# Two-layer transformer trunk with latent attention, spatial gating, pooling and gated FFN

A Trainium2 kernel in Tile, and a series of changes to it. Each change is traced through the code, then its result is given.

The kernel keeps a 1024 by 1024 activation in SBUF as sixteen `xt` tiles, eight feature blocks for each of two 512-token halves, and runs two layers over it. In each layer every half passes through latent attention, a spatial gating unit and a pooling mixer, whose results `out_half` projects back into `xt`; `ffn` then serves both halves in six groups of hidden blocks. Weights arrive by DMA on the sync queue, and those that `split_w` loads are split into a high and a low `F32R` part, so that `mm3` can form each of their products from three matmuls; Scalar does activations and copies, Vector most elementwise work, and GpSimd the power in `rsqrt`. PSUM is divided into four `mm` banks, two `s`, one `t` and one `o`. The semaphore waits between accesses to a tile come from its recorded reads and writes, and each tag's slots are handed out in code order and given back after a tile's last access.

## The inputs

The reference program's inputs, by name, type and shape:

~~~text
x: float32 [1, 1024, 1024]
positions: int32 [1, 1024]
g_mix_norm: float32 [2, 1024]
w_in: float32 [2, 1024, 1184]
g_q_lat: float32 [2, 256]
w_q_up: float32 [2, 256, 384]
g_kv_lat: float32 [2, 128]
w_kv_up: float32 [2, 128, 768]
g_q_head: float32 [2, 96]
g_k_head: float32 [2, 96]
g_sgu_v: float32 [2, 256]
w_spatial: float32 [2, 4, 128, 128]
b_spatial: float32 [2, 4, 128]
w_pool: float32 [2, 4, 64, 64]
pool_scale: float32 [2, 256]
g_out_mla: float32 [2, 512]
g_out_sgu: float32 [2, 256]
g_out_pool: float32 [2, 256]
w_out: float32 [2, 1024, 1024]
g_ffn_norm: float32 [2, 1024]
w_gate: float32 [2, 1024, 2816]
w_up: float32 [2, 1024, 2816]
w_down: float32 [2, 2816, 1024]
~~~

## The kernel

This version passes the check below.

~~~python
import math
from contextlib import ExitStack
import numpy as np
import concourse.bass as bass
import concourse.tile as tile
from concourse import mybir
from concourse._compat import with_exitstack
F32 = mybir.dt.float32
F32R = mybir.dt.float32r
I32 = mybir.dt.int32
AF = mybir.ActivationFunctionType
ALU = mybir.AluOpType
AX = mybir.AxisListType
PSUM = bass.MemoryType.PSUM
P = 128
L = 2
T = 1024
D = 1024
NK = D // P
TH = 512
NH = 4
QK = 96
NOPE = 64
ROPE = 32
VH = 128
FT = 22
GROUPS = [2, 4, 4, 4, 4, 4]
EPS = 1e-6
SCALE = 1.0 / math.sqrt(QK)
NEG = -3.0e38
C_MIX, C_FFN, C_OUT, C_LAT, C_Q, C_K, C_B, C_PS = 0, 8, 16, 24, 27, 28, 29, 33
NCOL = 35
def _pieces(n):
    from fractions import Fraction
    pi = Fraction(314159265358979323846264338327950288419716939937510582097494459230781640628620899, 10 ** 80)
    v = 1 / (2 * pi)
    out = []
    for _ in range(n):
        e = math.floor(math.log2(float(v)))
        q = Fraction(2) ** (e - 11)
        c = (v // q) * q
        out.append(float(c))
        v -= c
    return out
TURN = _pieces(5)
INV_FREQ = (1.0 / (np.float32(10000.0) ** (np.arange(16, dtype=np.float32) / np.float32(16)))).astype(np.float32)
MAGIC = 1.5 * 2.0 ** 23
@with_exitstack
def trunk_kernel(ctx, tc, xin, pos, cols, w1, w2, w3, wq, wkv, gsgu, grope, wsp, wpl, wo, wg, wu, wd2, wd4,
                 ident_in, keep_in, caus_in, invf_in, cnt_in, out):
    nc = tc.nc
    V, S, G, PE = nc.vector, nc.scalar, nc.gpsimd, nc.tensor
    def pool(name, bufs, **kw):
        return ctx.enter_context(tc.tile_pool(name=name, bufs=bufs, **kw))
    cst = pool("cst", 1)
    sb = pool("sb", 1)
    mmp = pool("mmp", 4, space=PSUM)
    sp = pool("sp", 2, space=PSUM)
    tp = pool("tp", 1, space=PSUM)
    op = pool("op", 1, space=PSUM)
    cnt = [0]
    def nm(s):
        cnt[0] += 1
        return f"{s}{cnt[0]}"
    def sbt(tag, shape, bufs, dt=F32):
        return sb.tile([P] + list(shape), dt, tag=tag, bufs=bufs, name=nm(tag))
    def big(shape=(2, 512), dt=F32):
        return sbt("xin", shape, 16, dt)
    def kvact(shape=(2, 512), dt=F32):
        return sbt("kv", shape, 10, dt)
    def two():
        return sbt("two", (512,), 3)
    def tmp3(shape):
        return sbt("tmp3", shape, 2)
    def small(n=8):
        return sbt("sm", (8,), 24)[:, :n]
    def mm():
        return mmp.tile([P, 512], F32, tag="mm", name=nm("mm"))
    def tb():
        return tp.tile([P, 512], F32, tag="t", name=nm("t"))
    def const(shape, src, name, dt=F32):
        t = cst.tile([P] + list(shape), dt, tag=name, name=name)
        nc.sync.dma_start(t, src)
        return t
    xt = {}
    for hf in range(2):
        for k in range(NK):
            xt[hf, k] = cst.tile([P, TH], F32, tag=f"x{hf}_{k}", name=f"x{hf}_{k}")
    col = []
    for l in range(L):
        col.append(const((NCOL,), cols[l], f"col{l}"))
    for k in range(NK):
        nc.sync.dma_start(xt[0, k], xin[k, 0])
        if k == 0:
            pass
    ident = const((P,), ident_in, "ident")
    for k in range(NK):
        nc.scalar.dma_start(xt[1, k], xin[k, 1])
    caus = const((P,), caus_in, "caus")
    keep = const((P,), keep_in, "keep")
    cntt = const((2, 16), cnt_in, "cntt")
    invf = const((16,), invf_in, "invf")
    post = const((8,), pos, "post", I32)
    half = cst.tile([P, 8], F32, tag="half", name="half")
    V.memset(half, -0.5)
    cosT = cst.tile([P, 8, 16], F32, tag="cosT", name="cosT")
    sinT = cst.tile([P, 8, 16], F32, tag="sinT", name="sinT")
    halo = cst.tile([P, 2, 16], F32, tag="halo", name="halo")
    def rsqrt(t, n):
        G.tensor_tensor(t, t, half[:, :n], op=ALU.pow)
    def split_w(dram, n):
        raw = sbt("wraw", (512,), 3)
        nc.sync.dma_start(raw[:, :n], dram)
        hl = sbt("whl", (2, 512), 4, F32R)
        S.copy(hl[:, 0, :n], raw[:, :n])
        V.tensor_tensor(hl[:, 1, :n], raw[:, :n], hl[:, 0, :n].bitcast(F32), op=ALU.subtract)
        return hl
    def split_scaled(hl, src, g):
        S.activation(hl[:, 0, :], src, AF.Copy, scale=g)
        V.scalar_tensor_tensor(hl[:, 1, :], src, g, hl[:, 0, :].bitcast(F32), op0=ALU.mult, op1=ALU.subtract)
    def mm3(ps, a, b, asl, bsl, first, last):
        PE.matmul(ps, lhsT=a[:, 0, asl], rhs=b[:, 0, bsl], start=first, stop=False)
        PE.matmul(ps, lhsT=a[:, 0, asl], rhs=b[:, 1, bsl], start=False, stop=False)
        PE.matmul(ps, lhsT=a[:, 1, asl], rhs=b[:, 0, bsl], start=False, stop=last)
    def sumsq(acc, src, first):
        if first:
            S.activation(acc, src, AF.Square)
        else:
            q = two()
            S.activation(q, src, AF.Square)
            V.tensor_add(acc, acc, q)
    def col_stats(acc, n):
        t = tb()
        for j in range(4):
            PE.transpose(t[:, j * P:(j + 1) * P], acc[:, j * P:(j + 1) * P], ident)
        r = small(4)
        V.reduce_sum(r, t.rearrange("p (j f) -> p j f", j=4), axis=AX.X)
        V.tensor_scalar(r, r, 1.0 / n, EPS, op0=ALU.mult, op1=ALU.add)
        rsqrt(r, 4)
        return r
    def row_bcast(r):
        t = tb()
        for j in range(4):
            PE.transpose(t[:, j * P:(j + 1) * P], r[:, j:j + 1].to_broadcast([P, P]), ident)
        o = sbt("rrow", (512,), 2)
        S.copy(o, t)
        return o
    def rope_tables():
        ang = two()[:, :128].rearrange("p (a b) -> p a b", a=8)
        pf = small(8)
        V.tensor_copy(pf, post)
        V.tensor_tensor(ang, pf.unsqueeze(2).to_broadcast([P, 8, 16]),
                        invf.unsqueeze(1).to_broadcast([P, 8, 16]), op=ALU.mult)
        ang = ang.rearrange("p a b -> p (a b)")
        ah = sbt("two", (512,), 3, F32R)
        V.tensor_copy(ah[:, :128], ang)
        ahf = ah[:, :128].bitcast(F32)
        V.tensor_tensor(ang, ang, ahf, op=ALU.subtract)
        pr = big((8, 128))
        rd = big((8, 128))
        tot = two()[:, :128]
        parts = [(ahf, c) for c in TURN[:4]] + [(ang, c) for c in TURN[:4]]
        for j, (a, c) in enumerate(parts):
            V.tensor_scalar(pr[:, j, :], a, c, None, op0=ALU.mult)
        def frac(p, r):
            V.tensor_scalar(r, p, MAGIC, None, op0=ALU.add)
            V.tensor_scalar(r, r, MAGIC, None, op0=ALU.subtract)
            V.tensor_tensor(p, p, r, op=ALU.subtract)
        frac(pr, rd)
        frac(pr, rd)
        V.reduce_sum(tot, pr.rearrange("p j f -> p f j"), axis=AX.X)
        for a, c in ((ahf, TURN[4]), (ang, TURN[4])):
            V.scalar_tensor_tensor(tot, a, c, tot, op0=ALU.mult, op1=ALU.add)
        r = rd[:, 0, :]
        frac(tot, r)
        S.activation(sinT.rearrange("p a b -> p (a b)"), tot, AF.Sin, scale=6.283185)
        V.tensor_scalar(tot, tot, 0.25, None, op0=ALU.add)
        frac(tot, r)
        S.activation(cosT.rearrange("p a b -> p (a b)"), tot, AF.Sin, scale=6.283185)
    def layer_consts(l):
        w = {}
        w["wq"] = const((2, 384), wq[l], "wq")
        w["wkv"] = const((768,), wkv[l], "wkv")
        w["gsgu"] = const((256,), gsgu[l], "gsgu")
        w["grope"] = const((2, 32), grope[l], "grope")
        w["wpl"] = const((2, 128), wpl[l], "wpl")
        w["wsp"] = const((4, 128), wsp[l], "wsp")
        V.tensor_tensor(w["wsp"], w["wsp"], keep.unsqueeze(1).to_broadcast([P, 4, P]), op=ALU.mult)
        return w
    def gcol(l, base, k, n=P):
        return col[l][:n, base + k:base + k + 1]
    def zin(l, hf, k):
        hl = sbt("zi", (2, 512), 2, F32R)
        split_scaled(hl, xt[hf, k], gcol(l, C_MIX, k))
        return hl
    def z1(l, hf):
        acc = sbt("acc", (512,), 3)
        ps = []
        for k in range(NK):
            sumsq(acc, xt[hf, k], k == 0)
            a = zin(l, hf, k)
            w = split_w(w1[l, k], 416)
            for t in range(4):
                if k == 0:
                    ps.append(mm())
                mm3(ps[t][:, :416], a, w, slice(t * P, (t + 1) * P), slice(0, 416), k == 0, k == NK - 1)
        r = col_stats(acc, D)
        lats = []
        ss = small(8)
        for t in range(4):
            lat = sbt("lat", (416,), 4)
            S.copy(lat, ps[t][:, :416])
            q = two()
            S.activation(q[:, :256], lat[:, :256], AF.Square, accum_out=ss[:, t:t + 1])
            S.activation(q[:, 256:384], lat[:, 256:384], AF.Square, accum_out=ss[:, 4 + t:5 + t])
            lats.append(lat)
        c = small(8)
        r2 = small(4)
        V.tensor_tensor(r2, r, r, op=ALU.mult)
        V.scalar_tensor_tensor(c[:, 0:4], ss[:, 0:4], 1.0 / 256, r2, op0=ALU.mult, op1=ALU.mult)
        V.scalar_tensor_tensor(c[:, 4:8], ss[:, 4:8], 1.0 / 128, r2, op0=ALU.mult, op1=ALU.mult)
        V.tensor_scalar(c, c, EPS, None, op0=ALU.add)
        rsqrt(c, 8)
        V.tensor_tensor(c[:, 0:4], c[:, 0:4], r, op=ALU.mult)
        V.tensor_tensor(c[:, 4:8], c[:, 4:8], r, op=ALU.mult)
        return lats, r, c
    def mla_proj(l, hf, w, lats, r, c, kts, vts, qts):
        for t in range(4):
            lat = lats[t]
            qk = big((8, 96))
            V.tensor_scalar(qk[:, 4:8, 64:96], lat[:, 384:416].unsqueeze(1).to_broadcast([P, 4, 32]),
                            r[:, t:t + 1], None, op0=ALU.mult)
            S.activation(lat[:, 0:256], lat[:, 0:256], AF.Copy, scale=c[:, t:t + 1])
            S.activation(lat[:, 256:384], lat[:, 256:384], AF.Copy, scale=c[:, 4 + t:5 + t])
            tps = tb()
            for j in range(3):
                PE.transpose(tps[:, j * P:(j + 1) * P], lat[:, j * P:(j + 1) * P], ident)
            lt = tmp3((3, 128))
            V.tensor_tensor(lt, tps[:, :384].rearrange("p (a b) -> p a b", a=3),
                            col[l][:, C_LAT:C_LAT + 3].unsqueeze(2).to_broadcast([P, 3, P]), op=ALU.mult)
            pq = mm()
            PE.matmul(pq[:, :384], lhsT=lt[:, 0, :], rhs=w["wq"][:, 0, :], start=True, stop=False)
            PE.matmul(pq[:, :384], lhsT=lt[:, 1, :], rhs=w["wq"][:, 1, :], start=False, stop=True)
            S.copy(qk[:, 0:4, :].rearrange("p a b -> p (a b)"), pq[:, :384])
            pk = mm()
            PE.matmul(pk[:, :256], lhsT=lt[:, 2, :], rhs=w["wkv"][:, 0:256], start=True, stop=True)
            V.tensor_copy(qk[:, 4:8, 0:64], pk[:, :256].rearrange("p (a b) -> p a b", a=4))
            pv = mm()
            PE.matmul(pv, lhsT=lt[:, 2, :], rhs=w["wkv"][:, 256:768], start=True, stop=True)
            pair = hf * 2 + t // 2
            if t % 2 == 0:
                vts[pair] = kvact()
                kts[pair] = kvact((4, 256))
                qts[pair] = kvact((4, 256)) if hf == 0 else big((4, 256))
            S.copy(vts[pair][:, t % 2, :], pv)
            sq = tmp3((8, 96))
            S.activation(sq, qk, AF.Square)
            rs = small(8)
            V.reduce_sum(rs, sq, axis=AX.X)
            V.tensor_scalar(rs, rs, 1.0 / QK, EPS, op0=ALU.mult, op1=ALU.add)
            rsqrt(rs, 8)
            V.tensor_tensor(qk, qk, rs.unsqueeze(2).to_broadcast([P, 8, QK]), op=ALU.mult)
            xr = qk[:, :, 64:96]
            V.tensor_tensor(qk[:, 0:4, 64:96], qk[:, 0:4, 64:96],
                            w["grope"][:, 0:1, :].to_broadcast([P, 4, 32]), op=ALU.mult)
            V.tensor_tensor(qk[:, 4:8, 64:96], qk[:, 4:8, 64:96],
                            w["grope"][:, 1:2, :].to_broadcast([P, 4, 32]), op=ALU.mult)
            tt = hf * 4 + t
            rt = tmp3((3, 8, 32))
            cb = cosT[:, tt:tt + 1, :].to_broadcast([P, 8, 16])
            sb_ = sinT[:, tt:tt + 1, :].to_broadcast([P, 8, 16])
            V.tensor_tensor(rt[:, 0, :, 0:16], xr[:, :, 0:16], cb, op=ALU.mult)
            V.tensor_tensor(rt[:, 0, :, 16:32], xr[:, :, 16:32], cb, op=ALU.mult)
            V.tensor_tensor(rt[:, 1, :, 0:16], xr[:, :, 16:32], sb_, op=ALU.mult)
            V.tensor_tensor(rt[:, 1, :, 16:32], xr[:, :, 0:16], sb_, op=ALU.mult)
            V.tensor_tensor(xr[:, :, 0:16], rt[:, 0, :, 0:16], rt[:, 1, :, 0:16], op=ALU.subtract)
            V.tensor_tensor(xr[:, :, 16:32], rt[:, 0, :, 16:32], rt[:, 1, :, 16:32], op=ALU.add)
            for j, (dst, cc) in enumerate(((qts[pair], C_Q), (kts[pair], C_K))):
                tq = tb()
                for h in range(4):
                    PE.transpose(tq[:QK, h * P:(h + 1) * P], qk[:, 4 * j + h, :], ident)
                S.activation(dst[:QK, :, (t % 2) * P:(t % 2 + 1) * P],
                             tq[:QK].rearrange("p (a b) -> p a b", a=4), AF.Copy, scale=gcol(l, cc, 0, QK))
    def z2(l, hf):
        ps = []
        for k in range(NK):
            a = zin(l, hf, k)
            w = split_w(w2[l, k], 512)
            for t in range(4):
                if k == 0:
                    ps.append(mm())
                mm3(ps[t], a, w, slice(t * P, (t + 1) * P), slice(0, 512), k == 0, k == NK - 1)
        uvs = []
        for pr in range(2):
            uv = big((2, 512))
            for j in range(2):
                S.copy(uv[:, j, :], ps[2 * pr + j])
            uvs.append(uv)
        return uvs
    def sgu(l, hf, w, uvs, r, mix):
        ss = small(4)
        for t in range(4):
            q = two()
            S.activation(q[:, :256], uvs[t // 2][:, t % 2, 256:512], AF.Square, accum_out=ss[:, t:t + 1])
        c = small(4)
        V.tensor_tensor(c, r, r, op=ALU.mult)
        V.scalar_tensor_tensor(c, ss, 1.0 / 256, c, op0=ALU.mult, op1=ALU.mult)
        V.tensor_scalar(c, c, EPS, None, op0=ALU.add)
        rsqrt(c, 4)
        V.tensor_tensor(c, c, r, op=ALU.mult)
        sg = small(4)
        for pr in range(2):
            uv = uvs[pr]
            for j in range(2):
                t = 2 * pr + j
                V.scalar_tensor_tensor(uv[:, j, 256:512], uv[:, j, 256:512], c[:, t:t + 1], w["gsgu"],
                                       op0=ALU.mult, op1=ALU.mult)
            pz = mm()
            for h in range(4):
                PE.matmul(pz[:, h * P:(h + 1) * P], lhsT=w["wsp"][:, h, :],
                          rhs=uv[:, :, 256 + h * 64:256 + (h + 1) * 64], start=True, stop=True)
            zc = two()
            V.tensor_tensor(zc.rearrange("p (h x) -> p h x", h=4), pz.rearrange("p (h x) -> p h x", h=4),
                            col[l][:, C_B:C_B + 4].unsqueeze(2).to_broadcast([P, 4, P]), op=ALU.add)
            zv = zc.rearrange("p (h c x) -> p h c x", h=4, c=2)
            for j in range(2):
                t = 2 * pr + j
                u = uv[:, j, 0:256].rearrange("p (h x) -> p h x", h=4)
                V.scalar_tensor_tensor(u, zv[:, :, j, :], r[:, t:t + 1], u, op0=ALU.mult, op1=ALU.mult)
                S.activation(uv[:, j, 256:512], uv[:, j, 0:256], AF.Square, accum_out=sg[:, t:t + 1])
        V.tensor_scalar(sg, sg, 1.0 / 256, EPS, op0=ALU.mult, op1=ALU.add)
        rsqrt(sg, 4)
        for t in range(4):
            u = uvs[t // 2][:, t % 2, 0:256]
            V.tensor_scalar(u, u, sg[:, t:t + 1], None, op0=ALU.mult)
        for f in range(2):
            tps = tb()
            for t in range(4):
                PE.transpose(tps[:, t * P:(t + 1) * P], uvs[t // 2][:, t % 2, f * P:(f + 1) * P], ident)
            mix[4 + f] = big((2, 512), F32R)
            split_scaled(mix[4 + f], tps, gcol(l, C_OUT, 4 + f))
    def z3(l, hf, r):
        ps = [mm(), mm()]
        for k in range(NK):
            a = zin(l, hf, k)
            w = split_w(w3[l, k], 256)
            for f in range(2):
                mm3(ps[f], w, a, slice(f * P, (f + 1) * P), slice(0, 512), k == 0, k == NK - 1)
        rr = row_bcast(r)
        pins = []
        for f in range(2):
            pin = sbt("pin", (528,), 2)
            if hf == 0:
                V.memset(pin[:, 0:16], 0.0)
            else:
                V.tensor_copy(pin[:, 0:16], halo[:, f, :])
            V.tensor_tensor(pin[:, 16:528], ps[f], rr, op=ALU.mult)
            if hf == 0:
                V.tensor_copy(halo[:, f, :], pin[:, 512:528])
            pins.append(pin)
        return pins
    def pool_mix(l, hf, w, pins, mix):
        acc = sbt("acc", (512,), 3)
        for f in range(2):
            pin = pins[f]
            sums = tmp3((528,))
            more = tmp3((528,))
            V.tensor_add(sums[:, 1:528], pin[:, 1:528], pin[:, 0:527])
            if f == 0:
                V.tensor_add(more[64:128, 3:528], sums[64:128, 3:528], sums[64:128, 1:526])
            else:
                V.tensor_add(more[:, 3:528], sums[:, 3:528], sums[:, 1:526])
                V.tensor_add(sums[:, 7:528], more[:, 7:528], more[:, 3:524])
                V.tensor_add(more[64:128, 15:528], sums[64:128, 15:528], sums[64:128, 7:520])
            wins = ((2, 4), (8, 16))[f]
            o = 16
            if hf == 0:
                for src, lo in ((sums, 0), (more, 64)):
                    s16 = src[lo:lo + 64, 16:32]
                    V.tensor_tensor(s16, s16, cntt[lo:lo + 64, f, :], op=ALU.mult)
                    V.tensor_tensor(pin[lo:lo + 64, 16:32], s16, pin[lo:lo + 64, 16:32], op=ALU.subtract)
                o = 32
            for src, lo, win in ((sums, 0, wins[0]), (more, 64, wins[1])):
                V.scalar_tensor_tensor(pin[lo:lo + 64, o:528], src[lo:lo + 64, o:528], 1.0 / win,
                                       pin[lo:lo + 64, o:528], op0=ALU.mult, op1=ALU.subtract)
            py = mm()
            PE.matmul(py, lhsT=w["wpl"][:, f, :], rhs=pin[:, 16:528], start=True, stop=True)
            S.activation(pin[:, 16:528], py, AF.Copy, scale=gcol(l, C_PS, f))
            sumsq(acc, pin[:, 16:528], f == 0)
        rc = col_stats(acc, 256)
        rr = row_bcast(rc)
        for f in range(2):
            y = pins[f][:, 16:528]
            V.tensor_tensor(y, y, rr, op=ALU.mult)
            mix[6 + f] = big((2, 512), F32R)
            split_scaled(mix[6 + f], y, gcol(l, C_OUT, 6 + f))
    def attention(l, hf, kts, vts, qts, mix):
        acc = sbt("acc", (512,), 3)
        for h in range(4):
            po = op.tile([P, 512], F32, tag="o", name=nm("o"))
            for ii in range(4):
                i = hf * 4 + ii
                nk = (i + 1) * P
                nch = (nk + 511) // 512
                qT = qts[i // 2][:QK, h, (i % 2) * P:(i % 2 + 1) * P]
                nmx = small(2)
                ps = []
                for c in range(nch):
                    s = sp.tile([P, 512], F32, tag="s", name=nm("s"))
                    w = min(512, nk - c * 512)
                    for o in range(0, w, 256):
                        n = min(256, w - o)
                        PE.matmul(s[:, o:o + n], lhsT=qT, rhs=kts[(c * 512 + o) // 256][:QK, h, :n],
                                  start=True, stop=True)
                    if c == nch - 1:
                        V.tensor_tensor(s[:, w - P:w], s[:, w - P:w], caus, op=ALU.add)
                    V.tensor_reduce(nmx[:, c:c + 1], s[:, :w], axis=AX.X, op=ALU.max, negate=True)
                    ps.append((s, w))
                b = small(1)
                if nch == 2:
                    V.tensor_scalar(b, nmx[:, 0:1], nmx[:, 1:2], SCALE, op0=ALU.min, op1=ALU.mult)
                else:
                    V.tensor_scalar(b, nmx[:, 0:1], SCALE, None, op0=ALU.mult)
                p = big((1024,))
                sm = small(2)
                for c, (s, w) in enumerate(ps):
                    S.activation(p[:, c * 512:c * 512 + w], s[:, :w], AF.Exp, bias=b, scale=SCALE,
                                 accum_out=sm[:, c:c + 1])
                if nch == 2:
                    V.tensor_tensor(sm[:, 0:1], sm[:, 0:1], sm[:, 1:2], op=ALU.add)
                V.reciprocal(sm[:, 0:1], sm[:, 0:1])
                V.tensor_scalar(p[:, :nk], p[:, :nk], sm[:, 0:1], None, op0=ALU.mult)
                for j0 in range(0, i + 1, 4):
                    nj = min(4, i + 1 - j0)
                    tps = tb()
                    for j in range(nj):
                        PE.transpose(tps[:, j * P:(j + 1) * P], p[:, (j0 + j) * P:(j0 + j + 1) * P], ident)
                    pt = sbt("pt", (512,), 2)
                    if j0 == 0:
                        S.copy(pt[:, :nj * P], tps[:, :nj * P])
                    else:
                        V.tensor_copy(pt[:, :nj * P], tps[:, :nj * P])
                    for j in range(nj):
                        jj = j0 + j
                        PE.matmul(po[:, ii * P:(ii + 1) * P], lhsT=vts[jj // 2][:, jj % 2, h * P:(h + 1) * P],
                                  rhs=pt[:, j * P:(j + 1) * P], start=jj == 0, stop=jj == i)
            o = two()
            S.copy(o, po)
            sumsq(acc, o, h == 0)
            mix[h] = big((2, 512), F32R)
            split_scaled(mix[h], o, gcol(l, C_OUT, h))
        return row_bcast(col_stats(acc, 512))
    def out_half(l, hf, part, mix, rr=None, acc=None):
        k0 = 0 if part else 4
        for d in range(NK):
            w = split_w(wo[l, d, part], 512)
            ps = mm()
            for k in range(4):
                mm3(ps, w, mix[k0 + k], slice(k * P, (k + 1) * P), slice(0, 512), k == 0, k == 3)
            x = xt[hf, d]
            if rr is None:
                V.tensor_add(x, x, ps)
            else:
                q = two()
                V.tensor_tensor(q, ps, rr, op=ALU.mult)
                V.tensor_add(x, x, q)
                sumsq(acc, x, d == 0)
    def norm2(l, hf, acc):
        rr = row_bcast(col_stats(acc, D))
        xn = []
        for k in range(NK):
            q = two()
            V.scalar_tensor_tensor(q, xt[hf, k], gcol(l, C_FFN, k), rr, op0=ALU.mult, op1=ALU.mult)
            hl = big((2, 512), F32R)
            S.copy(hl[:, 0, :], q)
            V.tensor_tensor(hl[:, 1, :], q, hl[:, 0, :].bitcast(F32), op=ALU.subtract)
            xn.append(hl)
        return xn
    def ffn(l, xns):
        f0 = 0
        full = slice(0, 512)
        for g, ng in enumerate(GROUPS):
            lastg = g == len(GROUPS) - 1
            acts = {}
            for f in range(f0, f0 + ng):
                sl = []
                for mat in range(2):
                    dram = (wg, wu)[mat]
                    ws = [split_w(dram[l, f, kh], 512) for kh in range(2)]
                    for hf in range(2):
                        ps = mm()
                        for k in range(NK):
                            mm3(ps, ws[k // 4], xns[hf][k], slice((k % 4) * P, (k % 4 + 1) * P), full,
                                k == 0, k == NK - 1)
                        if mat == 0:
                            a = sbt("sl", (512,), 3)
                            S.activation(a, ps, AF.Silu)
                            sl.append(a)
                        else:
                            a = sl[hf]
                            V.tensor_tensor(a, ps, a, op=ALU.mult)
                            hl = kvact((2, 512), F32R)
                            S.copy(hl[:, 0, :], a)
                            V.tensor_tensor(hl[:, 1, :], a, hl[:, 0, :].bitcast(F32), op=ALU.subtract)
                            acts[hf, f - f0] = hl
            for hfs in (((0,), (1,)) if lastg else ((0, 1),)):
                for d in range(NK):
                    src = wd2[l, d] if g == 0 else wd4[l, g - 1, d]
                    w = split_w(src, ng * P)
                    for hf in hfs:
                        ps = mm()
                        for j in range(ng):
                            mm3(ps, w, acts[hf, j], slice(j * P, (j + 1) * P), full, j == 0, j == ng - 1)
                        V.tensor_add(xt[hf, d], xt[hf, d], ps)
                        if lastg and l == L - 1:
                            nc.sync.dma_start(out[d, hf], xt[hf, d])
            f0 += ng
    for l in range(L):
        w = layer_consts(l)
        kts, vts, qts = {}, {}, {}
        xns = []
        for hf in range(2):
            mix = {}
            lats, r, c = z1(l, hf)
            if l == 0 and hf == 0:
                rope_tables()
            mla_proj(l, hf, w, lats, r, c, kts, vts, qts)
            uvs = z2(l, hf)
            sgu(l, hf, w, uvs, r, mix)
            pins = z3(l, hf, r)
            pool_mix(l, hf, w, pins, mix)
            out_half(l, hf, 0, mix)
            rr = attention(l, hf, kts, vts, qts, mix)
            acc = sbt("acc", (512,), 3)
            out_half(l, hf, 1, mix, rr, acc)
            xns.append(norm2(l, hf, acc))
        ffn(l, xns)
_ORDER = ["x", "pos", "cols", "w1", "w2", "w3", "wq", "wkv", "gsgu", "grope", "wsp", "wpl", "wo", "wg", "wu",
          "wd2", "wd4", "ident", "keep", "caus", "invf", "cnt"]
def _layout(i):
    f = np.float32
    a = {k: np.asarray(v) for k, v in i.items()}
    o = {}
    o["x"] = a["x"][0].T.reshape(NK, P, 2, TH).transpose(0, 2, 1, 3)
    o["pos"] = a["positions"][0].reshape(8, P).T
    cols = np.zeros((L, P, NCOL), f)
    cols[:, :, C_MIX:C_MIX + 8] = a["g_mix_norm"].reshape(L, 8, P).transpose(0, 2, 1)
    cols[:, :, C_FFN:C_FFN + 8] = a["g_ffn_norm"].reshape(L, 8, P).transpose(0, 2, 1)
    gout = np.concatenate([a["g_out_mla"], a["g_out_sgu"], a["g_out_pool"]], 1)
    cols[:, :, C_OUT:C_OUT + 8] = gout.reshape(L, 8, P).transpose(0, 2, 1)
    cols[:, :, C_LAT:C_LAT + 2] = a["g_q_lat"].reshape(L, 2, P).transpose(0, 2, 1)
    cols[:, :, C_LAT + 2] = a["g_kv_lat"]
    cols[:, :, C_Q:C_Q + 2] = 1.0
    cols[:, :NOPE, C_Q] = a["g_q_head"][:, :NOPE]
    cols[:, :NOPE, C_K] = a["g_k_head"][:, :NOPE]
    cols[:, :, C_B:C_B + 4] = a["b_spatial"].transpose(0, 2, 1)
    cols[:, :, C_PS:C_PS + 2] = a["pool_scale"].reshape(L, 2, P).transpose(0, 2, 1)
    o["cols"] = cols
    wi = a["w_in"].reshape(L, NK, P, -1)
    o["w1"] = wi[..., 0:416]
    o["w2"] = wi[..., 416:928]
    o["w3"] = wi[..., 928:1184]
    o["wq"] = a["w_q_up"].reshape(L, 2, P, 384).transpose(0, 2, 1, 3)
    kv = a["w_kv_up"].reshape(L, P, NH, NOPE + VH)
    o["wkv"] = np.concatenate([kv[..., :NOPE].reshape(L, P, 256), kv[..., NOPE:].reshape(L, P, 512)], 2)
    o["gsgu"] = np.broadcast_to(a["g_sgu_v"][:, None, :], (L, P, 256))
    gr = np.stack([a["g_q_head"][:, NOPE:], a["g_k_head"][:, NOPE:]], 1)
    o["grope"] = np.broadcast_to(gr[:, None], (L, P, 2, ROPE))
    o["wsp"] = a["w_spatial"].transpose(0, 3, 1, 2)
    wpl = np.zeros((L, P, 2, P), f)
    for g in range(4):
        s = (g % 2) * 64
        wpl[:, s:s + 64, g // 2, s:s + 64] = a["w_pool"][:, g]
    o["wpl"] = wpl
    wo = a["w_out"].reshape(L, 2, 4, P, NK, P).transpose(0, 4, 1, 3, 2, 5)[:, :, ::-1]
    o["wo"] = wo.reshape(L, NK, 2, P, 512)
    for n, s in (("wg", "w_gate"), ("wu", "w_up")):
        o[n] = a[s].reshape(L, 2, 4, P, FT, P).transpose(0, 4, 1, 3, 2, 5).reshape(L, FT, 2, P, 512)
    wd = a["w_down"].reshape(L, FT, P, NK, P)
    o["wd2"] = wd[:, :2].transpose(0, 3, 2, 1, 4).reshape(L, NK, P, 256)
    o["wd4"] = wd[:, 2:].reshape(L, 5, 4, P, NK, P).transpose(0, 1, 4, 3, 2, 5).reshape(L, 5, NK, P, 512)
    o["ident"] = np.eye(P, dtype=f)
    s, t = np.arange(P)[:, None], np.arange(P)[None, :]
    o["keep"] = (t >= s).astype(f)
    o["caus"] = np.where(t > s, f(NEG), f(0)).astype(f)
    o["invf"] = np.broadcast_to(INV_FREQ, (P, 16))
    t1 = np.arange(1, 17, dtype=f)
    cnt = np.zeros((P, 2, 16), f)
    for g, win in enumerate((2, 4, 8, 16)):
        cnt[(g % 2) * 64:(g % 2) * 64 + 64, g // 2, :] = f(1) / np.minimum(t1, f(win))
    o["cnt"] = cnt
    return [np.ascontiguousarray(o[k]) for k in _ORDER]
def kernel(**inputs):
    import concourse.bacc as bacc
    from concourse.bass_utils import run_bass_kernel_spmd
    nc = bacc.Bacc("TRN2", target_bir_lowering=False, num_devices=1, dynamic_dma_scratch_size=1024)
    arrays, args = {}, []
    for name, a in zip(_ORDER, _layout(inputs)):
        arrays[f"in_{name}_dram"] = a
        args.append(nc.dram_tensor(f"in_{name}_dram", a.shape, mybir.dt.from_np(a.dtype), kind="ExternalInput").ap())
    args.append(nc.dram_tensor("out_dram", (NK, 2, P, TH), F32, kind="ExternalOutput").ap())
    with tile.TileContext(nc) as tc:
        trunk_kernel(tc, *args)
    r = run_bass_kernel_spmd(nc, [arrays], core_ids=[0])
    o = r.results[0]["out_dram"]
    return np.ascontiguousarray(o.transpose(0, 2, 1, 3).reshape(D, T).T[None])
~~~

## The check

Each version is built for the chip and then run in the instruction-level simulator with its race detector on. The run must end, and the outputs must be finite and agree with the reference within bounds. A version can fail by a data race (a PSUM bank conflict among them), a semaphore race, a deadlock, NaN or inf, wrong values, a read of memory that it has not written, or a refusal by the build. The simulator fills memory that was never written with NaN and refuses most reads of bytes that still belong to an earlier tile. Tile gives a tile its slot at its first write; tiles of one tag take their slots in the order in which the code first writes them, while other ready work may be reordered; a deadlock over slots is found when the kernel is built.

## Change 1, to the kernel above

~~~diff
--- before.py
+++ after.py
@@ -69,7 +69,7 @@
     def kvact(shape=(2, 512), dt=F32):
         return sbt("kv", shape, 10, dt)
     def two():
-        return sbt("two", (512,), 3)
+        return sbt("two", (512,), 4)
     def tmp3(shape):
         return sbt("tmp3", shape, 2)
     def small(n=8):
@@ -108,12 +108,12 @@
     halo = cst.tile([P, 2, 16], F32, tag="halo", name="halo")
     def rsqrt(t, n):
         G.tensor_tensor(t, t, half[:, :n], op=ALU.pow)
-    def split_w(dram, n):
+    def split_w(dram, n, eng=None):
         raw = sbt("wraw", (512,), 3)
         nc.sync.dma_start(raw[:, :n], dram)
         hl = sbt("whl", (2, 512), 4, F32R)
         S.copy(hl[:, 0, :n], raw[:, :n])
-        V.tensor_tensor(hl[:, 1, :n], raw[:, :n], hl[:, 0, :n].bitcast(F32), op=ALU.subtract)
+        (eng or G).tensor_tensor(hl[:, 1, :n], raw[:, :n], hl[:, 0, :n].bitcast(F32), op=ALU.subtract)
         return hl
     def split_scaled(hl, src, g):
         S.activation(hl[:, 0, :], src, AF.Copy, scale=g)
@@ -142,7 +142,7 @@
         t = tb()
         for j in range(4):
             PE.transpose(t[:, j * P:(j + 1) * P], r[:, j:j + 1].to_broadcast([P, P]), ident)
-        o = sbt("rrow", (512,), 2)
+        o = sbt("rrow", (512,), 3)
         S.copy(o, t)
         return o
     def rope_tables():
@@ -152,7 +152,7 @@
         V.tensor_tensor(ang, pf.unsqueeze(2).to_broadcast([P, 8, 16]),
                         invf.unsqueeze(1).to_broadcast([P, 8, 16]), op=ALU.mult)
         ang = ang.rearrange("p a b -> p (a b)")
-        ah = sbt("two", (512,), 3, F32R)
+        ah = sbt("two", (512,), 4, F32R)
         V.tensor_copy(ah[:, :128], ang)
         ahf = ah[:, :128].bitcast(F32)
         V.tensor_tensor(ang, ang, ahf, op=ALU.subtract)
@@ -435,7 +435,7 @@
                     tps = tb()
                     for j in range(nj):
                         PE.transpose(tps[:, j * P:(j + 1) * P], p[:, (j0 + j) * P:(j0 + j + 1) * P], ident)
-                    pt = sbt("pt", (512,), 2)
+                    pt = sbt("pt", (512,), 3)
                     if j0 == 0:
                         S.copy(pt[:, :nj * P], tps[:, :nj * P])
                     else:
@@ -493,7 +493,7 @@
                             mm3(ps, ws[k // 4], xns[hf][k], slice((k % 4) * P, (k % 4 + 1) * P), full,
                                 k == 0, k == NK - 1)
                         if mat == 0:
-                            a = sbt("sl", (512,), 3)
+                            a = two()
                             S.activation(a, ps, AF.Silu)
                             sl.append(a)
                         else:
@@ -519,21 +519,30 @@
         w = layer_consts(l)
         kts, vts, qts = {}, {}, {}
         xns = []
-        for hf in range(2):
-            mix = {}
-            lats, r, c = z1(l, hf)
-            if l == 0 and hf == 0:
-                rope_tables()
-            mla_proj(l, hf, w, lats, r, c, kts, vts, qts)
-            uvs = z2(l, hf)
-            sgu(l, hf, w, uvs, r, mix)
-            pins = z3(l, hf, r)
-            pool_mix(l, hf, w, pins, mix)
-            out_half(l, hf, 0, mix)
-            rr = attention(l, hf, kts, vts, qts, mix)
-            acc = sbt("acc", (512,), 3)
-            out_half(l, hf, 1, mix, rr, acc)
-            xns.append(norm2(l, hf, acc))
+        mix = ({}, {})
+        la, ra, ca = z1(l, 0)
+        if l == 0:
+            rope_tables()
+        mla_proj(l, 0, w, la, ra, ca, kts, vts, qts)
+        lb, rb, cb = z1(l, 1)
+        uva = z2(l, 0)
+        mla_proj(l, 1, w, lb, rb, cb, kts, vts, qts)
+        rra = attention(l, 0, kts, vts, qts, mix[0])
+        sgu(l, 0, w, uva, ra, mix[0])
+        pina = z3(l, 0, ra)
+        pool_mix(l, 0, w, pina, mix[0])
+        uvb = z2(l, 1)
+        rrb = attention(l, 1, kts, vts, qts, mix[1])
+        out_half(l, 0, 0, mix[0])
+        sgu(l, 1, w, uvb, rb, mix[1])
+        pinb = z3(l, 1, rb)
+        pool_mix(l, 1, w, pinb, mix[1])
+        acca = sbt("acc", (512,), 3)
+        out_half(l, 0, 1, mix[0], rra, acca)
+        out_half(l, 1, 0, mix[1])
+        accb = sbt("acc", (512,), 3)
+        out_half(l, 1, 1, mix[1], rrb, accb)
+        xns = [norm2(l, 0, acca), norm2(l, 1, accb)]
         ffn(l, xns)
 _ORDER = ["x", "pos", "cols", "w1", "w2", "w3", "wq", "wkv", "gsgu", "grope", "wsp", "wpl", "wo", "wg", "wu",
           "wd2", "wd4", "ident", "keep", "caus", "invf", "cnt"]
~~~

The change interleaves the two halves' stages within each layer, moves the low-part subtraction in `split_w` to GpSimd, resizes `two`, `rrow` and `pt`, and puts the SiLU tiles in `two`. Two things are to be checked: whether the `xin` tiles live together during `attention(l, 1, ...)` and the following `sgu` fit in 16 slots, and whether `rra` and `rrb` keep their `rrow` slots until `out_half` reads them.

When `attention(l, 1, ...)` begins, the `xin` tiles still to be read are eight of `mix[0]`, two of `uvb`, and `qts[2]` and `qts[3]`: twelve. At `h == 3` three tiles of `mix[1]` and one `p` join them, 8 + 2 + 2 + 3 + 1 = 16. The last uses of `p`, `qts[2]` and `qts[3]` come before `mix[1][3]` is written, which leaves 8 + 2 + 4 = 14. `out_half(l, 0, 0, mix[0])` then finishes four, so `sgu` reaches eleven with `mix[1][4]`, and the last reads of `uvb` come before `mix[1][5]` is written. Sixteen slots cover each point, and since a tag's slots go in code order, the earliest waiting write finds one. In `kv`, `qts[0]` and `qts[1]` now stay live through `mla_proj(l, 1, ...)`, and with four `vts` and four `kts` they make ten of ten. The operands of the GpSimd subtraction are all tiles of the SBUF pool `sb`.

`rra` is last read in `out_half(l, 0, 1, mix[0], rra, acca)` and `rrb` in `out_half(l, 1, 1, mix[1], rrb, accb)`. Meanwhile `z3(l, 1, rb)` and then `pool_mix` each need one `rr`, and the first is fully read before the second is written. That is three live tiles in three `rrow` slots, so each write finds a slot, and both rows keep theirs until their last access. In bytes, `two`, `rrow` and `pt` gain 2 KiB each and three 2 KiB `sl` slots go.

Verdict: it passes the check.

Result: the version passed the check.

## Change 2, to the kernel above

~~~diff
--- before.py
+++ after.py
@@ -69,7 +69,7 @@
     def kvact(shape=(2, 512), dt=F32):
         return sbt("kv", shape, 10, dt)
     def two():
-        return sbt("two", (512,), 3)
+        return sbt("two", (512,), 4)
     def tmp3(shape):
         return sbt("tmp3", shape, 2)
     def small(n=8):
@@ -108,12 +108,12 @@
     halo = cst.tile([P, 2, 16], F32, tag="halo", name="halo")
     def rsqrt(t, n):
         G.tensor_tensor(t, t, half[:, :n], op=ALU.pow)
-    def split_w(dram, n):
+    def split_w(dram, n, eng=None):
         raw = sbt("wraw", (512,), 3)
         nc.sync.dma_start(raw[:, :n], dram)
         hl = sbt("whl", (2, 512), 4, F32R)
         S.copy(hl[:, 0, :n], raw[:, :n])
-        V.tensor_tensor(hl[:, 1, :n], raw[:, :n], hl[:, 0, :n].bitcast(F32), op=ALU.subtract)
+        (eng or G).tensor_tensor(hl[:, 1, :n], raw[:, :n], hl[:, 0, :n].bitcast(F32), op=ALU.subtract)
         return hl
     def split_scaled(hl, src, g):
         S.activation(hl[:, 0, :], src, AF.Copy, scale=g)
@@ -128,7 +128,7 @@
         else:
             q = two()
             S.activation(q, src, AF.Square)
-            V.tensor_add(acc, acc, q)
+            G.tensor_tensor(acc, acc, q, op=ALU.add)
     def col_stats(acc, n):
         t = tb()
         for j in range(4):
@@ -142,7 +142,7 @@
         t = tb()
         for j in range(4):
             PE.transpose(t[:, j * P:(j + 1) * P], r[:, j:j + 1].to_broadcast([P, P]), ident)
-        o = sbt("rrow", (512,), 2)
+        o = sbt("rrow", (512,), 3)
         S.copy(o, t)
         return o
     def rope_tables():
@@ -152,7 +152,7 @@
         V.tensor_tensor(ang, pf.unsqueeze(2).to_broadcast([P, 8, 16]),
                         invf.unsqueeze(1).to_broadcast([P, 8, 16]), op=ALU.mult)
         ang = ang.rearrange("p a b -> p (a b)")
-        ah = sbt("two", (512,), 3, F32R)
+        ah = sbt("two", (512,), 4, F32R)
         V.tensor_copy(ah[:, :128], ang)
         ahf = ah[:, :128].bitcast(F32)
         V.tensor_tensor(ang, ang, ahf, op=ALU.subtract)
@@ -435,7 +435,7 @@
                     tps = tb()
                     for j in range(nj):
                         PE.transpose(tps[:, j * P:(j + 1) * P], p[:, (j0 + j) * P:(j0 + j + 1) * P], ident)
-                    pt = sbt("pt", (512,), 2)
+                    pt = sbt("pt", (512,), 3)
                     if j0 == 0:
                         S.copy(pt[:, :nj * P], tps[:, :nj * P])
                     else:
@@ -493,7 +493,7 @@
                             mm3(ps, ws[k // 4], xns[hf][k], slice((k % 4) * P, (k % 4 + 1) * P), full,
                                 k == 0, k == NK - 1)
                         if mat == 0:
-                            a = sbt("sl", (512,), 3)
+                            a = two()
                             S.activation(a, ps, AF.Silu)
                             sl.append(a)
                         else:
~~~

The change moves the low-part subtraction in `split_w` and the accumulation in `sumsq` to GpSimd, resizes `two`, `rrow` and `pt`, and puts the SiLU tiles in `two`. Two things are to be checked: whether GpSimd can read and write every operand it now receives, including the `F32R` half of `hl`, and whether the tiles held in `two` by `ffn` and its neighbours always leave a slot obtainable.

In `split_w` GpSimd reads `raw`, which the sync DMA filled, and `hl[:, 0, :n].bitcast(F32)`, and writes `hl[:, 1, :n]`. In `sumsq` it reads `acc` and `q` and writes `acc`. The tags `wraw`, `whl`, `acc` and `two` all belong to the SBUF pool `sb`; attention's PSUM tile passes through `S.copy(o, po)` before `sumsq` sees it. The Trainium skill's page "PSUM — Partial Sum Buffer" bars GpSimd from PSUM, and every operand here lies outside it. Both inputs of the subtraction are fp32 views, and `F32R` is a four-byte output element, so the half is written in place.

`ffn` holds two `two` tiles, the SiLU results of both halves, until the split after the up-projection has read them. `norm2`, `z1`, `sgu`, `pool_mix` and `out_half` hold one, `attention` two (`o` and `q`), `rope_tables` three (`ang`, `ah`, `tot`). Each set ends inside its own function, so the peak is three of four slots. The three added 2 KiB slots equal the three `sl` slots removed, so the pool keeps its size.

Verdict: it passes the check.

Result: the version passed the check.

## Change 3, to the kernel above

~~~diff
--- before.py
+++ after.py
@@ -108,7 +108,7 @@
     halo = cst.tile([P, 2, 16], F32, tag="halo", name="halo")
     def rsqrt(t, n):
         G.tensor_tensor(t, t, half[:, :n], op=ALU.pow)
-    def split_w(dram, n):
+    def split_w(dram, n, eng=None):
         raw = sbt("wraw", (512,), 3)
         nc.sync.dma_start(raw[:, :n], dram)
         hl = sbt("whl", (2, 512), 4, F32R)
@@ -128,7 +128,7 @@
         else:
             q = two()
             S.activation(q, src, AF.Square)
-            V.tensor_add(acc, acc, q)
+            G.tensor_tensor(acc, acc, q, op=ALU.add)
     def col_stats(acc, n):
         t = tb()
         for j in range(4):
~~~

The change moves the addition into `acc` in `sumsq` from the Vector engine to GpSimd and adds an unused `eng` parameter to `split_w`. Two things are to be checked: whether `acc` and `q` lie in SBUF at every call of `sumsq`, and whether each GpSimd update of `acc` is ordered after the Scalar write of `q` and before the transposes in `col_stats`.

`sumsq` is called from `z1`, `pool_mix`, `attention` and `out_half`. In each the accumulator comes from `sbt("acc", (512,), 3)` and the square from `two()`, both tags of the SBUF pool `sb`. `attention` passes `o`, already moved out of PSUM by `S.copy(o, po)`, and it is Scalar's `S.activation(q, src, AF.Square)` that reads the source. All three GpSimd operands are therefore in SBUF.

In `z1` Scalar writes `acc` at `k == 0`; the seven later trips each write `q` on Scalar and then update `acc` on GpSimd. The recorded accesses give an edge from each Scalar write to its addition through `q`, from each addition to the next through `acc`, and from the seventh to the transposes in `col_stats`. Semaphores follow those edges. The additions are elementwise, and core k serves partitions 16k to 16k+15 of each one (the Trainium skill, "GPSIMD Engine Reference"), so a core rereads its own share. Each `q` leaves its slot after the addition; `two` peaks at three of three, in `rope_tables`.

Verdict: it passes the check.

Result: the version passed the check.

## Change 4, on top of change 1

~~~diff
--- before.py
+++ after.py
@@ -108,12 +108,12 @@
     halo = cst.tile([P, 2, 16], F32, tag="halo", name="halo")
     def rsqrt(t, n):
         G.tensor_tensor(t, t, half[:, :n], op=ALU.pow)
-    def split_w(dram, n, eng=None):
+    def split_w(dram, n):
         raw = sbt("wraw", (512,), 3)
         nc.sync.dma_start(raw[:, :n], dram)
         hl = sbt("whl", (2, 512), 4, F32R)
         S.copy(hl[:, 0, :n], raw[:, :n])
-        (eng or G).tensor_tensor(hl[:, 1, :n], raw[:, :n], hl[:, 0, :n].bitcast(F32), op=ALU.subtract)
+        V.tensor_tensor(hl[:, 1, :n], raw[:, :n], hl[:, 0, :n].bitcast(F32), op=ALU.subtract)
         return hl
     def split_scaled(hl, src, g):
         S.activation(hl[:, 0, :], src, AF.Copy, scale=g)
@@ -128,7 +128,7 @@
         else:
             q = two()
             S.activation(q, src, AF.Square)
-            V.tensor_add(acc, acc, q)
+            G.tensor_tensor(acc, acc, q, op=ALU.add)
     def col_stats(acc, n):
         t = tb()
         for j in range(4):
~~~

The change returns the low-part subtraction in `split_w` to the Vector engine, drops its `eng` parameter, and moves the accumulation in `sumsq` to GpSimd, keeping the interleaved halves. Two things are to be checked: whether `acca` and `accb` are complete before `norm2` reads them, and whether the `two` slots that `sumsq` fills are released by GpSimd without a cyclic wait in the interleaved order.

`acca` is first written by Scalar in `out_half(l, 0, 1, mix[0], rra, acca)` at `d == 0`, where `sumsq` squares straight into it. For `d` from 1 to 7 GpSimd adds one `q` each time. `accb` is built by the same eight trips in `out_half(l, 1, 1, ...)`. `norm2(l, 0, acca)` and `norm2(l, 1, accb)` stand after both and open with `col_stats`, whose transposes read the accumulator and so wait for the seventh addition. The two tiles live together in three `acc` slots, so the second finds a slot while the first is still held.

Each `q` is released by the GpSimd addition a line after its Scalar write. That addition needs `acc` and `q`, both produced by earlier code. The live counts in `two` are three in `rope_tables`, two in `attention` (`o` and `q`), two in `ffn`, and one in `z1`, `sgu`, `pool_mix`, `norm2` and `out_half`; each set closes within its function, whatever the order of halves. With four slots granted in code order, the earliest unissued writer finds one free, and no circle of waits can form.

Verdict: it passes the check.

Result: the version passed the check.

## Change 5, on top of change 1

~~~diff
--- before.py
+++ after.py
@@ -128,7 +128,7 @@
         else:
             q = two()
             S.activation(q, src, AF.Square)
-            V.tensor_add(acc, acc, q)
+            G.tensor_tensor(acc, acc, q, op=ALU.add)
     def col_stats(acc, n):
         t = tb()
         for j in range(4):
~~~

The change moves the addition into `acc` in `sumsq` to GpSimd, which in this version also performs the low-part subtraction in `split_w`. Two things are to be checked: whether the GpSimd work on `acc`, `whl` and `rsqrt` can be ordered without a cycle through the `two`, `wraw` and `whl` slots, and whether both operands of the addition are in SBUF at every `sumsq` call.

GpSimd now has three duties. In `split_w` it reads `raw` and the high half of `hl` after the DMA and `S.copy`, and frees `raw`; one of three `wraw` slots is in use at a time in code order. `hl` lasts until its matmuls, and `ffn` holds two (`ws`) of four `whl` slots. In `sumsq` it frees `q`; `two` peaks at three of four, with `ang`, `ah` and `tot`. `rsqrt` works in place on an `sm` tile. Every input comes from an earlier line.

The interleaved order is tight in `rrow`: `rra`, `rrb` and the `rr` of `z3(l, 1, rb)` or `pool_mix` make three of three. In `xin`, head 3 of `attention(l, 1, ...)` makes sixteen of sixteen, and in `kv` four `vts`, four `kts`, `qts[0]` and `qts[1]` make ten of ten. Since a tag's slots go in code order, the earliest unissued instruction has all earlier releases behind it and finds its slot, so GpSimd's work closes no circle.

For the addition, `acc` and `q` come from `sb` in all four callers; `attention` first moves `po` into `o` with `S.copy(o, po)`. Both operands are in SBUF.

Verdict: it passes the check.

Result: the version passed the check.

## Change 6, to the kernel above

~~~diff
--- before.py
+++ after.py
@@ -493,7 +493,7 @@
                             mm3(ps, ws[k // 4], xns[hf][k], slice((k % 4) * P, (k % 4 + 1) * P), full,
                                 k == 0, k == NK - 1)
                         if mat == 0:
-                            a = sbt("sl", (512,), 3)
+                            a = two()
                             S.activation(a, ps, AF.Silu)
                             sl.append(a)
                         else:
~~~

The change takes the SiLU output tile in `ffn` from the shared `two` tag, which has three slots, instead of from its own `sl` tag of three. Two things are to be checked: whether both halves' tiles in `sl` keep their data until the up-projection multiply and split have read them, and whether three `two` slots suffice where `ffn` meets `norm2` and the next layer's `z1`.

For one `f`, the `mat == 0` pass writes two tiles, `S.activation(a, ps, AF.Silu)` for `hf` 0 and 1. In the `mat == 1` pass `a = sl[hf]` is multiplied in place by `V.tensor_tensor(a, ps, a, op=ALU.mult)`, copied by Scalar into `hl[:, 0, :]`, and read last by the Vector subtraction. A slot returns only after all accesses of its tile, so the tile of half 1 stays whole while half 0 is finished. Two tiles are live; the third slot can take the next block's first SiLU tile.

`norm2` writes one `q` per `k` and reads it in the two lines that split it, so in code order no `q` is left when `ffn` starts. The last SiLU tile is read before the last group's down-projection, and the next `z1` holds one `q` at a time. The peak is `rope_tables`, with `ang`, `ah` and `tot`: three of three, in layer 0 before any `ffn`. Slots are granted in code order, so the earliest waiting write always obtains one. The pool shrinks by 6 KiB.

Verdict: it passes the check.

Result: the version passed the check.
